# A change to a kernel

A Trainium2 kernel in Tile. Each change is traced through the code before it is run; then its result is given, and at the end why.

## The inputs

From the reference program:

~~~python
D_MODEL = 1024
BATCH = 1
SEQ = 1024
DEPTH = 2
N_META = 16
N_A_LAYERS = DEPTH // 2
N_B_LAYERS = DEPTH - N_A_LAYERS
POOL_WINDOWS = (2, 4, 8, 16)
N_POOL_GROUPS = len(POOL_WINDOWS)
POOL_GROUP_DIM = D_MODEL // N_POOL_GROUPS
HEAD_DIM = 64
N_Q_HEADS = D_MODEL // HEAD_DIM
N_KV_HEADS = max(1, N_Q_HEADS // 8)
GROUP = N_Q_HEADS // N_KV_HEADS
ATTN_DIM = N_Q_HEADS * HEAD_DIM
KV_DIM = N_KV_HEADS * HEAD_DIM
WINDOW = 128
BLOCK = 128
N_BUCKETS = 32
MAX_DISTANCE = 128
D_FF = (((8 * D_MODEL + 2) // 3 + 255) // 256) * 256
EPS = 1e-6
PAD_FRONT = (-N_META) % BLOCK
kernel_name = "yoco_pool_swa_sink_hybrid"
_drawn_inputs = setup_inputs
def setup_inputs(seed: int = 0) -> dict:
    key = jax.random.key(seed)
    ks = jax.random.split(key, 24)
    f32 = jnp.float32
    def nrm(k, shape, scale):
        return jax.random.normal(k, shape, f32) * scale
    def gain(k, shape):
        return jnp.ones(shape, f32) + 0.05 * jax.random.normal(k, shape, f32)
    return {
        "x": nrm(ks[0], (BATCH, SEQ, D_MODEL), 1.0),
        "meta_tokens": nrm(ks[1], (N_META, D_MODEL), 1.0),
        "norm_mix_pre": gain(ks[2], (DEPTH, D_MODEL)),
        "norm_mix_post": gain(ks[3], (DEPTH, D_MODEL)),
        "norm_ffn_pre": gain(ks[4], (DEPTH, D_MODEL)),
        "norm_ffn_post": gain(ks[5], (DEPTH, D_MODEL)),
        "pool_w": nrm(ks[6], (N_A_LAYERS, N_POOL_GROUPS, POOL_GROUP_DIM, POOL_GROUP_DIM), POOL_GROUP_DIM ** -0.5),
        "pool_scale": gain(ks[7], (N_A_LAYERS, D_MODEL)) + 0.05 * jax.random.normal(ks[8], (N_A_LAYERS, D_MODEL), f32),
        "kv_norm": gain(ks[9], (D_MODEL,)),
        "w_k": nrm(ks[10], (D_MODEL, KV_DIM), D_MODEL ** -0.5),
        "b_k": nrm(ks[11], (KV_DIM,), 0.02),
        "w_v": nrm(ks[12], (D_MODEL, KV_DIM), D_MODEL ** -0.5),
        "b_v": nrm(ks[13], (KV_DIM,), 0.02),
        "w_q": nrm(ks[14], (N_B_LAYERS, D_MODEL, ATTN_DIM), D_MODEL ** -0.5),
        "b_q": nrm(ks[15], (N_B_LAYERS, ATTN_DIM), 0.02),
        "w_o": nrm(ks[16], (N_B_LAYERS, ATTN_DIM, D_MODEL), ATTN_DIM ** -0.5),
        "b_o": nrm(ks[17], (N_B_LAYERS, D_MODEL), 0.02),
        "sinks": nrm(ks[18], (N_B_LAYERS, N_Q_HEADS), 0.5),
        "rel_bias": nrm(ks[19], (N_BUCKETS, N_Q_HEADS), 0.3),
        "w_gate_up": nrm(ks[20], (DEPTH, D_MODEL, 2 * D_FF), D_MODEL ** -0.5),
        "w_down": nrm(ks[21], (DEPTH, D_FF, D_MODEL), D_FF ** -0.5),
    }
def setup_inputs(seed=0):
    import zlib
    import numpy as np
    out = dict(_drawn_inputs(seed))
    spreads = {}
    factors = {'b_k': 44.238, 'b_q': 5.253, 'sinks': 8.0}
    for name, (base, spread) in spreads.items():
        noise = np.random.default_rng([zlib.crc32(name.encode()), seed]).standard_normal(out[name].shape)
        drawn = base * np.exp(spread * noise) if base else spread * noise
        out[name] = __import__('jax').numpy.asarray(drawn.astype(out[name].dtype))
    for name, factor in factors.items():
        out[name] = (out[name] * factor).astype(out[name].dtype)
    return out
~~~

## The kernel

This version passes the check below. Parts that the changes do not touch are left out, as marked.

~~~python
import math
from contextlib import ExitStack
import concourse.bass as bass
import concourse.tile as tile
from concourse import mybir
from concourse.masks import make_identity
from concourse._compat import with_exitstack
F32 = mybir.dt.float32
F32R = mybir.dt.float32r
AF = mybir.ActivationFunctionType
ALU = mybir.AluOpType
P = 128
D = 1024
NK = D // P
L = 1040
NMETA = 16
DFF = 2816
NF = DFF // P
NH = 16
EPS = 1e-6
NEG = -1.0e30
WINDOWS = (2, 4, 8, 16)
CA = ((0, 528, 264), (528, 512, 512))
CB = ((16, 512, 512), (528, 512, 512))
C3 = float(3.0 * 2.0 ** (-2.0 / 3.0))
LNA = float(math.log(2.0) / -3.0)
(V_PRE0, V_POST0, V_FPRE0, V_FPOST0, V_KV, V_PRE1, V_POST1, V_FPRE1, V_FPOST1,
 V_SCALE, V_BO, V_BQ) = (8 * i for i in range(12))
V_BK, V_BV, V_SINK, NV = 96, 97, 98, 114
EW = 368
E_FROM, E_TO = 112, 256
BW = 240
WARM = 38
BASES = (0, 240, 480, 720, 800)
SQ_BUFS = 3
TAIL_POOL = ((0, 2, 4, 6), (0, 2, 4, 6), (1, 4))
TAIL_SUMMED = (8, 0)
TAIL_LAG = (1, 5, 0)
TAIL_AHEAD = (0, 0, 1)
SQUARE_DVE = ((0, 1),)
LO_POOL = ((1, 1), (2, 1))
MBAND_ENG = 'vggg'
TAIL = (slice(0, 256), slice(256, 512))
Q_FIRST = (12, 12)
ON_DVE = ("S2", "A22")
AHEAD = 2
FILL = (0.6, 3.8, 0.4)
FILL_S = 2.0
NORM_ENG = 'vvvg'
FILL_0 = (2.0, 4.0)
@with_exitstack
def trunk(ctx, tc, x_tok, x_ch, w_gu, w_dn, w_qkv, w_o, w_pool, vecs, bias, band, mband, out):
    nc = tc.nc
    PSUM = bass.MemoryType.PSUM
    cnt = [0]
    def name(s):
        cnt[0] += 1
        return f"{s}_{cnt[0]}"
    def pool(nm, bufs, side="left", space=None):
        kw = {} if space is None else {"space": space}
        if space is None:
            kw["side"] = side
        return tc.tile_pool(name=nm, bufs=bufs, reuse_waits="tile", **kw)
    dram = ctx.enter_context(tc.tile_pool(name="dram", bufs=1, space=bass.MemoryType.DRAM))
# ... lines 65 to 70 left out
    nrp = ctx.enter_context(pool("nrp", 1))
    ctx.enter_context(tc.manual_schedule(engines={nc.tensor.engine}))
    xs, actd, held_d = {}, {}, {}
    for st in range(3):
        for c in range(2):
            xs[st, c] = dram.tile([P, NK, CA[c][1]], F32, name=f"xs{st}{c}")
    for layer, ch in enumerate((CA, CB)):
        for c in range(2):
            actd[layer, c] = dram.tile([P, NF, ch[c][1]], F32, name=f"act{layer}{c}")
        held_d[layer] = dram.tile([P, Q_FIRST[layer], 2, ch[0][1]], F32, name=f"held{layer}")
    vec = const.tile([P, NV], F32, name="vec")
    nc.sync.dma_start(vec, vecs)
    nvec = const.tile([P, NV], F32, name="nvec")
    nc.vector.tensor_scalar(nvec, vec, -1.0, None, op0=ALU.mult)
    ones = const.tile([P, P], F32, name="ones")
    nc.vector.memset(ones, 1.0 / D)
    ident = const.tile([P, P], F32, name="ident")
    make_identity(nc, ident)
    epsb = const.tile([P, 1], F32, name="epsb")
    nc.vector.memset(epsb, EPS)
    lnab = const.tile([P, 1], F32, name="lnab")
# ... lines 92 to 94 left out
    def step():
        try:
            passed.append(next(background[0]))
        except StopIteration:
            background.pop(0)
            passed.clear()
    def tick(k=1):
        for _ in range(k):
            if background:
                step()
    def drain(mark=None):
        while background and (mark is None or mark not in passed):
            step()
    def push(gen):
        background.append(gen)
        return gen
    def drain_to(gen):
        while any(g is gen for g in background):
            step()
    def lnexp_table(after):
        ld = nc.scalar.preload_act_table_set("natural_log_exp_and_others")
        if after is not None:
            tc.add_manual_dep(ld.ins, after.ins.name,
                              mybir.DependencyInfo(mybir.DependencyClass.NoSync, mybir.DependencyReason.DATA),
                              reason="table for the norm")
        return ld
    def banks_of(newbank, n, s):
        return [(newbank()[:, :s], slice(i, i + s)) for i in range(0, n, s)]
    def mm3(ps, wh, wl, xh, xl, first, last):
        for a, b, st, sp in ((wh, xh, first, False), (wh, xl, False, False), (wl, xh, False, last)):
            for t, sl in ps:
                nc.tensor.matmul(t, a, b[:, sl], start=st, stop=sp)
    def split(hi, lo, src, eng=None):
        nc.scalar.copy(hi, src)
        (eng or nc.vector).tensor_tensor(lo, src, hi.bitcast(F32), op=ALU.subtract)
    def load_w(src, gain=None, pl=None, tag="w8", eng=None):
        w = (pl or wp).tile([P, 2, 1024], F32R, tag=tag, name=name("w8"))
        raw = rawp.tile([P, 1024], F32, tag="raw", name=name("raw"))
        nc.sync.dma_start(raw, src)
        if gain is not None:
            k = gain.shape[-1]
            v = raw.rearrange("p (k n) -> p k n", k=k)
            nc.gpsimd.tensor_tensor(v, v, gain.unsqueeze(2).to_broadcast([P, k, 1024 // k]), op=ALU.mult)
        split(w[:, 0], w[:, 1], raw, eng or nc.gpsimd)
        return w
    def rstd(msrc, n, h, dst, after):
        l = tmp.tile([P, n], F32, tag="sq", name=name("l"), bufs=SQ_BUFS)
        with tc.issue_after(lnexp_table(after).ins):
            for m, sl in msrc:
                nc.scalar.activation(l[:, sl], m, AF.Ln, bias=epsb)
            nc.scalar.activation(l, l, AF.Exp, bias=lnab, scale=-0.5)
        for m, sl in msrc:
            nc.vector.scalar_tensor_tensor(out=h[:, sl], in0=m, scalar=EPS, in1=l[:, sl], op0=ALU.add, op1=ALU.mult)
        nc.vector.tensor_tensor(h, h, l, op=ALU.mult)
        nc.vector.scalar_tensor_tensor(out=dst, in0=h, scalar=-C3, in1=l, op0=ALU.add, op1=ALU.mult)
    def mean_bc(ps, src, first=True, last=True):
        for t, sl in ps:
            mi = nc.tensor.matmul(t, ones, src[:, sl], start=first, stop=last)
        return mi
    class Squares:
        def __init__(self, n, s, newbank, eng=None, summed=None):
            self.n, self.s, self.newbank, self.eng = n, s, newbank, eng
            self.summed = (NK if summed is None else summed) if eng is not None else 0
            self.acc = tmp.tile([P, n], F32, tag="acc", name=name("acc"))
            self.k, self.wait, self.ps = 0, [], None
        def add(self, src):
            if self.summed and self.k == 0:
                nc.scalar.activation(self.acc, src, AF.Square)
            else:
                q = tmp.tile([P, self.n], F32, tag="sq", name=name("sq"), bufs=SQ_BUFS)
                nc.scalar.activation(q, src, AF.Square)
                if self.k < self.summed:
                    self.eng.tensor_tensor(self.acc, self.acc, q, op=ALU.add)
                else:
                    self.wait.append((q, self.k))
# ... lines 170 to 172 left out
        def start(self):
            if self.ps is None:
                self.ps = banks_of(self.newbank, self.n, self.s)
                if self.summed:
                    self.mi = mean_bc(self.ps, self.acc, True, self.summed == NK)
        def pop(self):
            self.start()
            q, k = self.wait.pop(0)
            self.mi = mean_bc(self.ps, q, k == 0, k == NK - 1)
        def mean(self):
            self.start()
            while self.wait:
                self.pop()
            return self.ps, self.mi, self.acc
    def whole(hi, lo):
        return lambda m: (hi[:, m], lo[:, m])
    def halves(t0, t1):
        return lambda m: ((t0, t1)[m // 4][:, m % 4], (t0, t1)[m // 4][:, 4 + m % 4])
    def split_x(dst, m, src, gpre, hi_eng="a"):
        hi, lo = dst(m)
        if gpre is None:
            if hi_eng == "v":
                nc.vector.tensor_copy(hi, src)
            else:
                nc.scalar.copy(hi, src)
            nc.vector.tensor_tensor(lo, src, hi.bitcast(F32), op=ALU.subtract)
        else:
            g = vec[:, gpre + m:gpre + m + 1]
# ... lines 201 to 204 left out
            nc.vector.scalar_tensor_tensor(out=lo, in0=src, scalar=g, in1=hi.bitcast(F32),
                                           op0=ALU.mult, op1=ALU.subtract)
    def follow(ins, prev):
        if prev is not None:
            tc.add_manual_dep(ins.ins, prev.ins.name,
                              mybir.DependencyInfo(mybir.DependencyClass.NoSync, mybir.DependencyReason.DATA),
                              reason="order of the blocks")
    def post_norm(sq, lag, y, cols, gpost, xsrc, xdst, pre_nr=None, nr_out=None, dst=None, gpre=None,
# ... lines 213 to 216 left out
        ps, mi, h = sq.mean()
        R = nrp.tile([P, n], F32, tag="R", name=name("R"))
        if pre_nr is None:
            rstd(ps, n, h, R, mi)
        else:
# ... lines 222 to 224 left out
            mi = nc.vector.tensor_tensor(R, R, pn, op=ALU.mult)
            rstd([(R, slice(0, n))], n, h, R, mi)
            nc.vector.tensor_tensor(R, R, pn, op=ALU.mult)
        for _ in range(lag_r):
# ... lines 229 to 232 left out
        prev, xl, late = None, {}, []
        op = ALU.subtract if pre_nr is None else ALU.add
        pairs = [(k, k + 4) if comb else (2 * k, 2 * k + 1) for k in range(4)]
        sl = [slice(a, b + 1, b - a) for a, b in pairs]
        def finish(z):
            k, i = divmod(z, 2)
# ... lines 239 to 247 left out
            if nr_out is not None:
                sq2.add(x)
            if i:
                nc.sync.dma_start(xdst[:, sl[k], cols], xl[k])
# ... lines 252 to 254 left out
        for z in range(NK):
            k, i = divmod(z, 2)
            m = pairs[k][i]
            if i == 0:
                if res is None:
                    xl[k] = xlp.tile([P, 2, n], F32, tag="xl", name=name("xl"))
# ... lines 261 to 282 left out
    def combine(k, x, gpre, n, X, x0):
        n0 = x0.shape[-1]
        g1 = xlp.tile([P, 2, n0], F32, tag="xl", name=name("g1"))
        g0 = xlp.tile([P, 2, n0], F32, tag="xl", name=name("g0"))
# ... lines 287 to 293 left out
        def out(w, src):
            split(X[w][:, k], X[w][:, 4 + k], src)
        nc.vector.tensor_tensor(g0[:, 0], g1[:, 0], g0[:, 0], op=ALU.subtract)
        out("T1", g0[:, 0])
        nc.vector.tensor_tensor(g1[:, 0], g1[:, 1], g1[:, 0], op=ALU.subtract)
        out("T3", g1[:, 0])
        out("B22", g1[:, 1])
        nc.vector.tensor_tensor(g1[:, 1], g1[:, 1], g0[:, 0], op=ALU.subtract)
        out("T2", g1[:, 1])
        nc.vector.tensor_tensor(g0[:, 1], g0[:, 1], g1[:, 1], op=ALU.subtract)
        out("T4", g0[:, 1])
    def load_x(dst, src, n, gpre, hi_eng="a"):
        for m in range(NK):
            if m % 2 == 0:
                xl = xlp.tile([P, 2, n], F32, tag="xl", name=name("xl"))
                nc.sync.dma_start(xl, src[:, m:m + 2])
            split_x(dst, m, xl[:, m % 2], gpre, hi_eng)
            yield
    def newbig(n, dt=F32R):
        return big.tile([P, NK, n], dt, tag="big", name=name("big"))
    def nr_tile(store, c, n):
        def f():
            store[c] = nrp.tile([P, n], F32, tag=f"nr{c}", name=name("nr"))
            return store[c]
        return f
    def gate_up(layer, chunks, X, nr, bank, extra, before, finish):
# ... lines 320 to 322 left out
        ring = [wp.tile([P, 2, 2, 512], F32R, tag="w8", name=name("ring")) for _ in range(4)]
        slots = [t[:, i] for t in ring for i in range(2)]
        def sv(t):
            return t[:, :n0].rearrange("p (a b) -> p a b", a=ns)
        def prod(b, w, x, first):
            for k in range(4):
                for z, (i, j) in enumerate(((0, 0), (0, 1), (1, 0))):
                    for a in range(ns):
                        nc.tensor.matmul(b[:, a, :s], w[:, i, k * P:k * P + P], X[x][:, 4 * j + k, a * s:a * s + s],
                                         start=first and k == 0 and z == 0, stop=k == 3 and z == 2,
                                         skip_group_check=not first)
                if k % 2:
                    tick()
        def raw_block(q, k2):
            raw = rawp.tile([P, 1024], F32, tag="raw", name=name("raw"))
            nc.sync.dma_start(raw, w_gu[layer, q, k2])
            return raw
        def gate0(b, t):
            nc.vector.tensor_tensor(sv(t), b[:, :, :s], sv(nr[0]), op=ALU.mult)
            nc.scalar.activation(t, t, AF.Silu, scale=-1.0)
# ... lines 343 to 345 left out
        def fetch(q, k2):
            if q < NF:
                if q % 2 == 0:
                    held_raw[q, k2] = raw_block(q, k2)
                else:
                    held_raw[q, k2] = more[:, k2]
                    nc.sync.dma_start(more[:, k2], w_gu[layer, q, k2])
        def raws(q):
            Q = blocks[q]
            if Q.w is None:
                G, U = held_raw.pop((q, 0)), held_raw.pop((q, 1))
                s1, s2 = (tmp.tile([P, 512], F32, tag="sq", name=name(x), bufs=SQ_BUFS) for x in ("s1", "s2"))
                A11, A12, A21, A22 = G[:, :512], G[:, 512:], U[:, :512], U[:, 512:]
                v(s1, A21, A22, op=ALU.add)
                v(A21, A11, A21, op=ALU.subtract)
                v(s2, A22, A21, op=ALU.subtract)
                Q.w = {"A11": A11, "A12": A12, "A22": A22, "S1": s1, "S2": s2, "S3": A21}
            return Q.w
        def operand(q, what):
            src = what() if callable(what) else raws(q)["S2" if what == "S4" else what]
            w = slots[count[0] % len(slots)]
            count[0] += 1
            split(w[:, 0], w[:, 1], src, nc.vector if what in ON_DVE else nc.gpsimd)
            if what == "S2":
                v(src, raws(q)["A12"], src, op=ALU.subtract)
            if what == ("A12" if q >= nfirst else "S2"):
                fetch(q + 2, 0)
            elif what == "A22":
                fetch(q + 2, 1)
            return w
        v = nc.vector.tensor_tensor
        count = [0]
        def run(jobs):
            ready = []
            for t, (_, _, job) in enumerate(jobs):
                while len(ready) < min(len(jobs), t + len(slots) - 1):
                    q, what, _ = jobs[len(ready)]
                    ready.append(operand(q, what))
                job(ready[t])
        def first(qs):
            jobs = []
            def p1(q):
                def job(w):
                    Q = blocks[q] = Block()
                    Q.b = bank()
                    prod(Q.b, w, "B11", True)
                    Q.s1 = tmp.tile([P, n0], F32, tag="tmp", name=name("s1"))
                    nc.scalar.copy(sv(Q.s1), Q.b[:, :, :s])
                    nc.sync.dma_start(held_d[layer][:, q, 0], Q.s1)
                return job
            def p2(q):
                def job(w):
                    Q = blocks[q]
                    prod(Q.b, w, "B21", False)
                    if q == 0:
                        finish()
                    t0 = tmp.tile([P, n0], F32, tag="tmp", name=name("t0"))
                    gate0(Q.b, t0)
                    nc.sync.dma_start(held_d[layer][:, q, 1], t0)
                return job
# ... lines 406 to 411 left out
            def weights(t):
                if t % 2 == 0:
                    pair[0] = rawp.tile([P, 2, 512], F32, tag="raw", name=name("raw"))
                    for i in range(2):
                        q, half, _ = jobs[t + i]
                        nc.sync.dma_start(pair[0][:, i], w_gu[layer, q, 0, :, 512 * half:512 * half + 512])
                return pair[0][:, t % 2]
            return [(q, lambda t=t: weights(t), job) for t, (q, half, job) in enumerate(jobs)]
        def steps(q):
            Q = blocks[q] = Block()
            Q.w, full = None, q >= Q_FIRST[layer]
            def held():
                Q.st = xlp.tile([P, 2, n0], F32, tag="xl", name=name("st"))
                Q.s1, Q.t0 = Q.st[:, 0], Q.st[:, 1]
            def p6(w):
                if not full:
                    held()
                    nc.sync.dma_start(Q.st, held_d[layer][:, q])
                Q.u2 = tmp.tile([P, n0], F32, tag="acc", name=name("u2"))
                Q.u3 = tmp.tile([P, n0], F32, tag="tmp", name=name("u3"))
                Q.b2 = bank()
                prod(Q.b2, w, "T2", True)
                v(sv(Q.u2), Q.b2[:, :, :s], sv(Q.s1), op=ALU.add)
            def p1(w):
                held()
                Q.b1 = bank()
                prod(Q.b1, w, "B11", True)
                nc.scalar.copy(sv(Q.s1), Q.b1[:, :, :s])
            def p2(w):
                prod(Q.b1, w, "B21", False)
                gate0(Q.b1, Q.t0)
            def p5(w):
                Q.b3 = bank()
                prod(Q.b3, w, "T1", True)
                v(sv(Q.u3), Q.b3[:, :, :s], sv(Q.u3), op=ALU.add)
            def p7(w):
                prod(Q.b2, w, "T3", False)
                v(sv(Q.u3), Q.b2[:, :, :s], sv(Q.s1), op=ALU.add)
            def p4(w):
                prod(Q.b2, w, "T4", False)
                v(sv(Q.s1), Q.b2[:, :, :s], sv(Q.s1), op=ALU.add)
                v(Q.s1, Q.s1, Q.t0, op=ALU.mult)
                nc.sync.dma_start(ad[0][:, q], Q.s1)
            def p3(w):
                prod(Q.b3, w, "B22", False)
                v(sv(Q.u2), Q.b3[:, :, :s], sv(Q.u2), op=ALU.add)
                t1, a1 = Q.u2[:, :n1], Q.u3[:, :n1]
                nc.gpsimd.tensor_tensor(t1, t1, nr[1], op=ALU.mult)
                nc.scalar.activation(t1, t1, AF.Silu, scale=-1.0)
                v(a1, a1, t1, op=ALU.mult)
                nc.sync.dma_start(ad[1][:, q], a1)
# ... lines 463 to 473 left out
        more = wp.tile([P, 2, 1024], F32, tag="w8", name=name("more"))
# ... lines 475 to 486 left out
    def down(layer, chunks, passes, newd, wd, a2, ar, done):
        z = [0]
        def wt():
            z[0] += 1
            return (wd if z[0] % 3 == 0 else wp).tile([P, 2, 1024], F32R, tag="w8", name=name("w8"))
        for c, cols, ms, late, latek in passes:
# ... lines 493 to 495 left out
            def mm(m, k):
                if m not in held:
                    held[m] = banks_of(newd, n, s)
                a, w = kept[k]
                o = (m - ms[0]) * P
                mm3(held[m], w[:, 0, o:o + P], w[:, 1, o:o + P], a[:, 0], a[:, 1], k == 0, k == NF - 1)
            for k in range(NF):
                nw = len(ms) * P
                w = wt()
                raw = rawp.tile([P, nw], F32, tag="raw", name=name("raw"))
                nc.sync.dma_start(raw, w_dn[layer, k * P:(k + 1) * P, ms[0] * P:ms[0] * P + nw])
                split(w[:, 0, :nw], w[:, 1, :nw], raw, nc.gpsimd)
                a = a2.tile([P, 2, n], F32R, tag="a2", name=name("a2"))
                at = ar.tile([P, n], F32, tag="ar", name=name("ar"))
# ... lines 510 to 524 left out
    def newbank():
        return cur["bank"]()
    y1p = pool("y1A", 1, "right")
    y1pool = y1p.__enter__()
    with pool("y0A", 1, "right") as y0pool, pool("wdA", 2, "right") as wd, pool("actA", 2) as actp, \
            pool("ppaA", 4, space=PSUM) as ppa, pool("ppdA", 4, space=PSUM) as ppd:
        def newa():
            return ppa.tile([P, 512], F32, tag="a", name=name("a"))
        def newd():
            return ppd.tile([P, 512], F32, tag="d", name=name("d"))
        cur["bank"] = newd
        lnexp_table(None)
        warm = newa()
        for i in range(WARM):
            nc.tensor.matmul(warm[:, :P], ones, ones, start=True, stop=True)
        E = actp.tile([P, 4, EW], F32R, tag="act", name="E")
        nb = 4 * (E_TO - E_FROM)
        first = y0pool.tile([P, nb + 2048], F32, tag="y", name="first")
        Ef = first[:, :nb].rearrange("p (g n) -> p g n", g=4)
        xtb = first[:, nb:].rearrange("p (i n) -> p i n", i=2)
        nc.gpsimd.memset(E.bitcast(F32), 0.0)
        E0 = xlp.tile([P, 4, BW], F32R, tag="xl", name="E0")
        nc.vector.memset(E0.bitcast(F32), 0.0)
        xta = y1pool.tile([P, 4, 1024], F32, tag="y", name="xta")
        M, xb, xt, ph, plo = [], {}, {}, {}, {}
        def token_load(i, h):
            k = 2 * i + h
            t0 = BASES[i] - NMETA + P * h
            xt[i, h] = raw = xta[:, k % 6] if k % 6 < 4 else xtb[:, k % 6 - 4]
            if t0 < 0:
                nc.vector.memset(raw[:NMETA], 0.0)
                nc.sync.dma_start(raw[NMETA:], x_tok[:P - NMETA, :])
            else:
                nc.sync.dma_start(raw, x_tok[t0:t0 + P, :])
        def token_block(i, h):
            xb[i, h] = (wd if i == 0 else wp).tile([P, 2, 1024], F32R, tag="w8", name=name("xr"))
            hi, lo = xb[i, h][:, 0], xb[i, h][:, 1]
            raw = xt[i, h]
            sc = const.tile([P, 4], F32, tag="sc", name=name("sc"), bufs=4)
            if (i, h) in SQUARE_DVE:
                nc.vector.tensor_tensor_reduce(out=hi, in0=raw, in1=raw, scale=1.0, scalar=0.0, op0=ALU.mult,
                                               op1=ALU.add, accum_out=sc[:, 0:1])
            else:
                nc.scalar.activation(hi, raw, AF.Square, accum_out=sc[:, 0:1])
            nc.vector.tensor_scalar(sc[:, 1:2], sc[:, 0:1], 1.0 / D, EPS, op0=ALU.mult, op1=ALU.add)
            nc.scalar.activation(sc[:, 2:3], sc[:, 1:2], AF.Ln)
            nc.scalar.activation(sc[:, 2:3], sc[:, 2:3], AF.Exp, bias=lnab, scale=-0.5)
            nc.vector.tensor_tensor(sc[:, 1:2], sc[:, 1:2], sc[:, 2:3], op=ALU.mult)
            nc.vector.tensor_tensor(sc[:, 1:2], sc[:, 1:2], sc[:, 2:3], op=ALU.mult)
            nc.vector.scalar_tensor_tensor(out=sc[:, 3:4], in0=sc[:, 1:2], scalar=-C3, in1=sc[:, 2:3],
                                           op0=ALU.add, op1=ALU.mult)
            if (i, h) in LO_POOL:
                nc.vector.tensor_scalar(raw, raw, sc[:, 3:4], None, op0=ALU.mult)
# ... lines 578 to 580 left out
            nc.vector.scalar_tensor_tensor(out=lo, in0=raw, scalar=sc[:, 3:4], in1=hi.bitcast(F32),
                                           op0=ALU.mult, op1=ALU.subtract)
        def band_window(i, ticks=False):
            o0, o1 = BASES[i], BASES[i] + BW
            if i == 4:
                o0 += BW - (o1 - BASES[i - 1] - BW)
            for cb in range(NK):
                g, cs = cb // 2, slice(cb * P, (cb + 1) * P)
                ps = newd()[:, :BW]
                terms = []
# ... lines 591 to 593 left out
                if i == 0:
                    x0 = xb[0, 0]
                    terms += [(x0[:32, 0, cs], M[g][:, 0]), (x0[:32, 1, cs], M[g][:, 0]), (x0[:32, 0, cs], M[g][:, 1])]
                for z, (a, b) in enumerate(terms):
                    nc.tensor.matmul(ps, a, b, start=z == 0, stop=z == len(terms) - 1)
                for c in range(2):
                    a, b = max(o0, CA[c][0]), min(o1, CA[c][0] + CA[c][1])
                    if a < b:
                        sl = slice(a - CA[c][0], b - CA[c][0])
                        split(ph[c][:, cb, sl], plo[c][:, cb, sl], ps[:, a - BASES[i]:b - BASES[i]])
                if ticks:
                    tick()
        def pool_linear(c, ph, plo, y, wps, sq):
            _, n, s = CA[c]
            for m in range(NK):
                g, nb = m // 2, m % 2
                ps = banks_of(newa, n, s)
                for kc in range(2):
                    o = ((g % 2) * 2 + kc) * 256 + nb * P
                    w = wps[g // 2]
                    mm3(ps, w[:, 0, o:o + P], w[:, 1, o:o + P], ph[:, 2 * g + kc], plo[:, 2 * g + kc],
                        kc == 0, kc == 1)
                for t, sl in ps:
                    nc.scalar.activation(y[:, m, sl], t, AF.Copy, scale=vec[:, V_SCALE + m:V_SCALE + m + 1])
                sq.add(y[:, m])
                tick()
        for h in range(2):
            token_load(0, h)
        nc.sync.dma_start(Ef, band)
        for q in range(2):
            mf = xlp.tile([32, 2, 2, BW], F32, tag="xl", name=name("mf"))
            nc.sync.dma_start(mf, mband[:, 2 * q:2 * q + 2])
            for g in range(2):
                mr = tmp.tile([32, 2, BW], F32R, tag=("tmp", "acc")[q], name=name("mr"))
# ... lines 628 to 655 left out
        y0 = y0pool.tile([P, NK, 528], F32, tag="y", name="yp0")
        sq = Squares(528, 264, newa, nc.gpsimd)
        pool_linear(0, ph[0], plo[0], y0, wps, sq)
        X = {"B11": newbig(528), "B21": newbig(528)}
        chain[0] = push(post_norm(sq, 4, y0, slice(0, 528), V_POST0, x_ch[:, :, 0:528], xs[0, 0], None,
                                  nr_tile(nr, 0, 528), halves(X["B11"], X["B21"]), V_FPRE0, bank2=newbank, lag_r=5,
                                  lag2=12, hi_eng="v"))
        band_window(3, True)
        band_window(4, True)
        y1 = y1pool.tile([P, NK, 512], F32, tag="y", name="yp1")
# ... lines 666 to 669 left out
    with pool("x2A", 1, "right") as p2, pool("x1A", 1, "right") as p1, pool("x3A", 1, "right") as p3, \
            pool("pguA", 4, space=PSUM) as pgu:
        def bank_a():
            return pgu.tile([P, 2, 512], F32, tag="g", name=name("g"))
        cur["bank"] = lambda: bank_a()[:, 0]
        for t, pl in (("T2", p2), ("T1", p1), ("T3", p3)):
            X[t] = pl.tile([P, NK, 528], F32R, tag="x", name=name(t))
        X["B22"], X["T4"] = newbig(528), newbig(528)
        chain[1] = push(post_norm(sq, 4, y1, slice(0, 512), V_POST0, x_ch[:, :, 528:], xs[0, 1], None,
                                  nr_tile(nr, 1, 512), None, V_FPRE0, pace=4, comb=(X, xs[0, 0])))
        gate_up(0, CA, X, nr, bank_a, lambda: y1pool.tile([P, 4096], F32R, tag="y", name="extra"),
                lambda: None, lambda: drain_to(chain[0]))
    y1p.__exit__(None, None, None)
    with pool("arA", 3, "right") as ar, pool("a2A", 4, "right") as a2, pool("wdA2", 2, "right") as wd, \
            pool("pdnA", 8, space=PSUM) as pdn:
        def newd():
            return pdn.tile([P, 512], F32, tag="d", name=name("d"))
        cur["bank"] = newd
        def done_a(c, cols, ms, held):
            n = CA[c][1]
# ... lines 690 to 698 left out
            for m in ms:
                for i, (t, sl) in enumerate(held[m]):
                    if (m + i) % 2:
                        nc.vector.tensor_copy(y[:, m, sl], t)
                    else:
                        nc.scalar.copy(y[:, m, sl], t)
            for m in ms:
                sqa[c].add(y[:, m])
            if c == 0 and ms[-1] == NK - 1:
                xa[0] = (newbig(n), newbig(n))
                chain[2] = push(post_norm(sqa[0], 1, y, slice(0, n), V_FPOST0, xs[0, 0], xs[1, 0], nr[0],
                                          nr_tile(nra, 0, n), whole(*xa[0]), lag2=100, pace=2))
        down(0, CA, ((0, slice(0, 528), range(4), 0, 1), (0, slice(0, 528), range(4, 8), 0, 1),
                     (1, slice(0, 512), range(8), 2, 3)), newd, wd, a2, ar, done_a)
        drain("x")
    wpb = []
    with pool("wdB", 2, "right") as wd, pool("wpb", 1, "right") as wpb_, pool("att", 2) as att, pool("pp_mm", 3, space=PSUM) as pp_mm, pool("pp_o", 1, space=PSUM) as pp_o, \
# ... lines 716 to 718 left out
        def bank(tag):
            return banks[tag].tile([P, 512], F32, tag=tag, name=name(tag))
        def spare(z):
            return wpb[0] if z else wp
        def newmm():
            return bank("mm")
        def newt():
            return bank("t")
        cur["bank"] = newt
        sqa[1].newbank = newmm
        background.append(post_norm(sqa[1], 2, ya_ffn[1], slice(0, 512), V_FPOST0, xs[0, 1], xs[1, 1], nr[1],
                                    nr_tile(nra, 1, 512), lag2=6))
        KK = big.tile([P, 2, 2, L], F32R, tag="big", name="KK")
        V = att.tile([P, 2, 2, 6 * P], F32R, tag="V", name="V", bufs=1)
        w_order = []
        def w_load():
            if w_order:
                src, g = w_order.pop(0)
                w_ahead.append(load_w(src, None if g is None else vec[:, g:g + NK], wd))
        def w_next():
            w = w_ahead.pop(0)
            w_load()
            return w
        def kv_evac(c, which, i, ps):
            t0, n, s = CA[c]
            sl = slice(i * s, (i + 1) * s)
            gsl = slice(t0 + i * s, t0 + (i + 1) * s)
            if which == 0:
                t = tmp.tile([P, s], F32, tag="tmp", name=name("kt"))
                nc.vector.tensor_tensor(t, ps, nra[c][:, sl], op=ALU.mult)
                nc.vector.tensor_scalar(t, t, nvec[:, V_BK:V_BK + 1], 0.125, op0=ALU.add, op1=ALU.mult)
                for kv in range(2):
                    src = t[64 * kv:64 * kv + 64]
                    own = KK[64 * kv:64 * kv + 64, kv, 0, gsl]
                    nc.scalar.copy(own, src)
                    nc.scalar.copy(KK[64 - 64 * kv:128 - 64 * kv, kv, 0, gsl], src)
                    for q in range(2):
                        nc.vector.tensor_tensor(KK[64 * q:64 * q + 64, kv, 1, gsl], src, own.bitcast(F32),
                                                op=ALU.subtract)
            else:
                if i == 0:
                    vts[c] = att.tile([P, n], F32, tag="vt", name=name("vt"), bufs=1)
                vT = vts[c]
                nc.vector.tensor_tensor(vT[:, sl], ps, nra[c][:, sl], op=ALU.mult)
                nc.scalar.activation(vT[:, sl], vT[:, sl], AF.Identity, scale=-1.0, bias=vec[:, V_BV:V_BV + 1])
        def kv_proj(c):
            t0, n, s = CA[c]
            hi, lo = xa[c]
            held = []
            for which in range(2):
                w = kvw[c, which] if c == 0 else w_next()
                for i in range(n // s):
                    sl = slice(i * s, (i + 1) * s)
                    ps = bank("s" if c == 0 and which == 0 else "mm")[:, :s]
                    for k in range(NK):
                        mm3([(ps, slice(0, s))], w[:, 0, k * P:(k + 1) * P], w[:, 1, k * P:(k + 1) * P],
                            hi[:, k, sl], lo[:, k, sl], k == 0, k == NK - 1)
                        if c == 0 and (2 * which + i, k) == (1, 1):
                            drain_to(chain[2])
                        if k % 4 == 3 and k < NK - 1:
                            yield 12 * s * 0.00042
                    held.append((c, which, i, ps))
                    while held and c in nra:
                        kv_evac(*held.pop(0))
                    yield 12 * s * 0.00042
        vts = {}
        def v_block(c, j):
            a = 0 if j == 0 else NMETA + P * (j - 1)
            rows = NMETA if j == 0 else P
            r = 64 + P * (j % 5)
            ps = bank("t")
            nc.tensor.transpose(ps[:rows, :P], vts[c][:, a - CA[c][0]:a - CA[c][0] + rows], ident)
            pv = ps[:rows, :P].rearrange("p (k d) -> p k d", k=2)
            hv = V[:rows, :, 0, r:r + 64]
            nc.scalar.copy(hv, pv)
            nc.vector.tensor_tensor(V[:rows, :, 1, r:r + 64], pv, hv.bitcast(F32), op=ALU.subtract)
        units = [(c, hg) for c in range(2) for hg in range(4)]
        nu = len(units)
        qs, os_, ya, bs, st, sqo = {}, {}, {}, {}, {}, {}
        def q_proj(u):
            c, hg = units[u]
            hi, lo = xa[c]
            o = NMETA if c == 0 else 0
            sl = slice(o, o + 512)
            q = None
            for j in range(2):
                w = w_next()
                ps = bank("mm")
                for k in range(NK):
                    mm3([(ps, slice(0, 512))], w[:, 0, k * P:(k + 1) * P], w[:, 1, k * P:(k + 1) * P], hi[:, k, sl],
                        lo[:, k, sl], k == 0, k == NK - 1)
                    if k % 2 and k < NK - 1:
                        yield 1.28
                t = tmp.tile([P, 512], F32, tag="tmp", name=name("qt"))
                nc.vector.tensor_tensor(t, ps, nra[c][:, sl], op=ALU.mult)
                if q is None:
                    qs[u] = q = spare(u in (2, 4, 6)).tile([P, 4, 512], F32R, tag="w8", name=name("qs"))
                m = 2 * hg + j
                for e in range(2):
                    hs, ls = slice(64 * e, 64 * e + 64), slice(64 - 64 * e, 128 - 64 * e)
                    nb = nvec[hs, V_BQ + m:V_BQ + m + 1]
                    nc.scalar.activation(q[hs, 2 * j + e], t[hs], AF.Identity, bias=nb)
                    nc.vector.scalar_tensor_tensor(out=q[ls, 2 * j + e], in0=t[hs], scalar=nb,
                                                   in1=q[hs, 2 * j + e].bitcast(F32), op0=ALU.add, op1=ALU.subtract)
                yield 1.28
        def o_proj(u):
            c, hg = units[u]
            if hg == 0:
                ya[c] = newbig(512, F32)
            o, y = os_[u], ya[c]
            if hg == 3:
                sqo[c] = Squares(512, 512, newmm, nc.vector)
            for half in range(2):
                w = w_next()
                for i in range(4):
                    m = 4 * half + i
                    ps = bank("mm")
                    for j in range(2):
                        ws = slice((4 * j + i) * P, (4 * j + i + 1) * P)
                        mm3([(ps, slice(0, 512))], w[:, 0, ws], w[:, 1, ws], o[:, 0, j], o[:, 1, j], j == 0, j == 1)
                    if hg == 0:
                        nc.scalar.activation(y[:, m], ps, AF.Identity, bias=vec[:, V_BO + m:V_BO + m + 1])
                    else:
                        nc.vector.tensor_tensor(y[:, m], ps, y[:, m], op=ALU.add)
                    if hg == 3:
                        sqo[c].add(y[:, m])
                    yield 1.28
            if u == 3:
                background.append(post_norm(sqo[0], 2, ya[0], slice(0, 512), V_POST1, *res[0], None,
                                            nr_tile(nr, 0, 512), lag2=20))
        def window(blk):
            u, b = divmod(blk, 4)
            c, hg = units[u]
            g = 4 * c + b
            q0 = NMETA + P * g
            w0, nw = (0, 144) if g == 0 else (q0 - P, 256)
            return u, b, c, hg, g, w0, nw
        def scores(blk):
            u, b, c, hg, g, w0, nw = window(blk)
            kv = hg // 2
            q, bt = qs[u], bs[u]
            p = att.tile([P, 4, 256], F32, tag="p", name=name("p"), bufs=AHEAD + 1)
            sm = att.tile([P, 5, 4], F32, tag="sm", name=name("sm"), bufs=4)
            mx, nm, su, es, ri = (sm[:, i] for i in range(5))
            sk = vec[:, V_SINK + 4 * hg:V_SINK + 4 * hg + 4]
            for j in range(2):
                ps = bank("s")
                for e in range(2):
                    hd = 2 * j + e
                    for hl in range(2):
                        nc.tensor.matmul(ps[:, 256 * e:256 * e + nw], q[:, hd, P * b:P * b + P],
                                         KK[:, kv, hl, w0:w0 + nw], start=hl == 0, stop=hl == 1)
                for e in range(2):
                    hd = 2 * j + e
                    nc.vector.tensor_tensor_reduce(out=p[:, hd, :nw], in0=ps[:, 256 * e:256 * e + nw],
                                                   in1=bt[:, hd, 256 - nw:], scale=1.0,
                                                   scalar=NEG, op0=ALU.add, op1=ALU.max,
                                                   accum_out=mx[:, hd:hd + 1])
            nc.vector.tensor_tensor(mx, mx, sk, op=ALU.max)
            nc.vector.tensor_scalar(nm, mx, -1.0, None, op0=ALU.mult)
            nc.vector.tensor_tensor(es, sk, nm, op=ALU.add)
            for hd in range(4):
                nc.scalar.activation(p[:, hd, :nw], p[:, hd, :nw], AF.Exp, bias=nm[:, hd:hd + 1],
                                     accum_out=su[:, hd:hd + 1])
            nc.scalar.activation(es, es, AF.Exp)
            nc.vector.tensor_tensor(su, su, es, op=ALU.add)
            nc.vector.reciprocal(ri, su)
            for hd in range(4):
                if NORM_ENG[hd] == "a":
                    nc.scalar.activation(p[:, hd, :nw], p[:, hd, :nw], AF.Copy, scale=ri[:, hd:hd + 1])
                else:
                    e = nc.vector if NORM_ENG[hd] == "v" else nc.gpsimd
                    e.tensor_scalar(p[:, hd, :nw], p[:, hd, :nw], ri[:, hd:hd + 1], None, op0=ALU.mult)
            st[blk] = p
        def probs_t(blk):
            u, b, c, hg, g, w0, nw = window(blk)
            p = st.pop(blk)
            pT = (wpb[0] if wpb else wp).tile([P, 2, 2, 512], F32R, tag="pT" if wpb else "w8", name=name("pT"))
            for k, (r, o) in enumerate(((nw - P, 0), (P, nw - P))):
                ps = bank("t")
                for i, hd in enumerate((0, 2, 1, 3)):
                    nc.tensor.transpose(ps[:r, i * P:(i + 1) * P], p[:, hd, o:o + r], ident)
                split(pT[:r, 0, k], pT[:r, 1, k], ps[:r])
            st[blk] = pT
        def weighted(blk):
            u, b, c, hg, g, w0, nw = window(blk)
            kv = hg // 2
            pT = st.pop(blk)
            po = bank("o")
            i = 0
            for k in range(2):
                r = (nw - P, P)[k]
                vb = (g + k) % 5
                for e in range(2):
                    vo = 64 + P * vb if e == 0 else P * vb
                    es_ = slice(256 * e, 256 * e + 256)
                    for vh, ph_ in ((0, 0), (0, 1), (1, 0)):
                        nc.tensor.matmul(po[:, :256], V[:r, kv, vh, vo:vo + P], pT[:r, ph_, k, es_],
                                         start=i == 0, stop=i == 11)
                        i += 1
            if b == 0:
                os_[u] = spare(u == 7).tile([P, 2, 2, 512], F32R, tag="w8", name=name("oT"))
            o = os_[u]
            pv = po[:, :256].rearrange("p (j t) -> p j t", j=2)
            hv = o[:, 0, :, P * b:P * b + P]
            nc.scalar.copy(hv, pv)
            nc.vector.tensor_tensor(o[:, 1, :, P * b:P * b + P], pv, hv.bitcast(F32), op=ALU.subtract)
        res = [(xs[1, 0][:, :, NMETA:], xs[2, 0][:, :, NMETA:]), (xs[1, 1], xs[2, 1])]
        fillers = []
        credit = [0.0]
        def fill(t):
            credit[0] += t
            while credit[0] > 0 and fillers:
                try:
                    credit[0] -= next(fillers[0])
                    tick()
                except StopIteration:
                    fillers.pop(0)
            credit[0] = min(credit[0], 0.0)
        def bias_load(u):
            bs[u] = att.tile([P, 4, 256], F32, tag="bias", name=name("bias"))
            hg = units[u][1]
            nc.sync.dma_start(bs[u], bias[:, 4 * hg:4 * hg + 4, :])
        bias_load(0)
        bias_load(1)
        order = {0: ("q1", "q2"), 1: ("q3", "o0"), 2: ("k1", "q4", "o1"), 3: ("q5", "o2"), 4: ("q6", "o3"),
                 5: ("q7", "o4"), 6: ("o5",), 7: ("o6",)}
        for f in [f for u in range(nu) for f in order[u]] + ["o7"]:
            hg = units[int(f[1])][1]
            for i in range(2):
                w_order.append({"q": (w_qkv[2 * hg + i], V_PRE1), "o": (w_o[2 * hg + i], None),
                                "k": (w_qkv[8 + i], V_KV)}[f[0]])
        w_load()
        def first_v():
            for hl in range(2):
                nc.gpsimd.memset(V[:, :, hl].rearrange("p k (a b) -> p k a b", b=P)[:, :, :, 0:64].bitcast(F32), 0.0)
            for j, t in enumerate(q_proj(0)):
                if 0 < j < 6:
                    v_block(0, j - 1)
                yield t
# ... lines 959 to 967 left out
        for u in range(nu):
            for b in range(4):
# ... lines 970 to 982 left out
                if blk == 28:
                    drain()
                    X = {"B11": newbig(512), "B21": newbig(512)}
# ... lines 986 to 999 left out
    with pool("x2B", 1, "right") as p2, pool("x1B", 1, "right") as p1, pool("x3B", 1, "right") as p3, \
            pool("x4B", 1, "right") as p4, pool("pguB", 8, space=PSUM) as pgu:
        def bank_b():
            return pgu.tile([P, 1, 512], F32, tag="g", name=name("g"))
        cur["bank"] = lambda: bank_b()[:, 0]
        for t, pl in (("T2", p2), ("T1", p1), ("T3", p3), ("T4", p4)):
            X[t] = pl.tile([P, NK, 512], F32R, tag="x", name=name(t))
        X["B22"] = newbig(512)
        sqo[1].newbank = newbank
        chain[1] = push(post_norm(sqo[1], 2, ya[1], slice(0, 512), V_POST1, *res[1], None, nr_tile(nr, 1, 512),
                                  None, V_FPRE1, bank2=newbank, pace=4, comb=(X, res[0][1])))
        gate_up(1, CB, X, nr, bank_b, lambda: newbig(512).rearrange("p a b -> p (a b)"),
                lambda: None, lambda: None)
    with pool("arB", 3, "right") as ar, pool("a2B", 4, "right") as a2, pool("wdB2", 2, "right") as wd, \
            pool("pdnB", 8, space=PSUM) as pdn:
        def newd():
            return pdn.tile([P, 512], F32, tag="d", name=name("d"))
        cur["bank"] = newd
        yb, rx, sqb = {}, {}, {}
        def done_b(c, cols, ms, held):
# ... lines 1020 to 1024 left out
            parts = (cols,) if c == 0 else TAIL
            for j, part in enumerate(parts):
                i, n = c + j, part.stop - part.start
                if i not in sqb:
                    sqb[i] = Squares(n, n, newbank, nc.vector if i < 2 else nc.gpsimd, (8, 4, 4)[i])
                for m in ms:
# ... lines 1031 to 1033 left out
                    else:
                        nc.scalar.copy(y[:, m, part], t[:, part])
                    sqb[i].add(y[:, m, part])
                if ms[-1] == NK - 1:
                    background.append(post_norm(sqb[i], TAIL_LAG[i], y, part, V_FPOST1, None, o, nr[c], res=rx[c],
                                                on_pool=TAIL_POOL[i], ahead=TAIL_AHEAD[i]))
            if c and ms[-1] == NK - 1:
                drain()
        down(1, CB, ((0, slice(0, 512), range(8), 0, 1), (1, slice(0, 512), range(4), 0, 1),
                     (1, slice(0, 512), range(4, 8), 0, 1)), newd, wd, a2, ar, done_b)
        drain()
def _bucket(d):
    if d < 16:
        return d
    v = math.log(d / 16.0) / math.log(8.0) * 16.0
    return min(31, 16 + int(v))
def _shape_constants():
    import numpy as np
    band = np.zeros((P, 4, E_TO - E_FROM), np.float32)
    mband = np.zeros((32, 4, 2, BW), np.float32)
    for gi, w in enumerate(WINDOWS):
        for t in range(P):
            x = P + t - NMETA - E_FROM
            band[t, gi, x:x + w] = -1.0 / w
            band[t, gi, x] += 1.0
        more = np.zeros((32, BW), np.float64)
# ... lines 1060 to 1068 left out
def kernel(**inputs):
# ... lines 1070 to 1072 left out
    I = {k: np.asarray(v) for k, v in inputs.items()}
    c = np.ascontiguousarray
    hs = np.concatenate([I["meta_tokens"], I["x"][0]], axis=0)
    band, mband = _shape_constants()
    def col(v):
        return v.reshape(-1, P).T
    vecs = np.concatenate(
        [col(I["norm_mix_pre"][0]), col(I["norm_mix_post"][0]), col(I["norm_ffn_pre"][0]), col(I["norm_ffn_post"][0]),
         col(I["kv_norm"]), col(I["norm_mix_pre"][1]), col(I["norm_mix_post"][1]), col(I["norm_ffn_pre"][1]),
         col(I["norm_ffn_post"][1]), col(I["pool_scale"][0]), col(I["b_o"][0]), col(I["b_q"][0]),
         col(I["b_k"]), col(I["b_v"]), np.tile(I["sinks"][0][None, :], (P, 1))], axis=1)
    def kblocks(w):
        n = w.shape[1] // P
        return c(w.reshape(NK, P, n, P).transpose(2, 1, 0, 3).reshape(n, P, NK * P))
# ... lines 1087 to 1093 left out
    bk = np.array([_bucket(int(v)) for v in range(P)])[np.clip(d, 0, P - 1)]
    bias = np.where(ok[:, None, :], I["rel_bias"][bk].transpose(0, 2, 1), np.float32(NEG))
    arrays = {
        "x_tok": hs, "x_ch": hs.T.reshape(NK, P, L).transpose(1, 0, 2), "w_gu": w_gu, "w_dn": I["w_down"],
        "w_qkv": w_qkv, "w_o": w_o, "w_pool": w_pool, "vecs": vecs, "bias": bias, "band": band,
        "mband": mband,
    }
    arrays = {k: c(v, dtype=np.float32) for k, v in arrays.items()}
    nc = _bacc.Bacc("TRN2", target_bir_lowering=False, num_devices=1)
    args = [nc.dram_tensor(k, v.shape, mybir.dt.from_np(v.dtype), kind="ExternalInput").ap() for k, v in arrays.items()]
    args.append(nc.dram_tensor("out", (P, NK, 1024), F32, kind="ExternalOutput").ap())
# ... lines 1105 to 1110 left out
~~~

## The check

Each version is built for the chip and then run in the instruction-level simulator with its race detector on. The run must end, and the outputs must be finite and agree with the reference within bounds. A version can fail by a data race, a semaphore race, a deadlock, NaN or inf, wrong values, a read of memory that it has not written, or a refusal by the build. The simulator fills memory that was never written with NaN and refuses most reads of bytes that still belong to an earlier tile. Tile gives a tile its slot at its first write; tiles of one tag take their slots in the order in which the code first writes them, while other ready work may be reordered; a deadlock over slots is found when the kernel is built.

## Change 1, to the kernel above

~~~diff
--- before.py
+++ after.py
@@ -814,12 +814,10 @@
                 if q is None:
                     qs[u] = q = spare(u in (2, 4, 6)).tile([P, 4, 512], F32R, tag="w8", name=name("qs"))
                 m = 2 * hg + j
-                for e in range(2):
-                    hs, ls = slice(64 * e, 64 * e + 64), slice(64 - 64 * e, 128 - 64 * e)
-                    nb = nvec[hs, V_BQ + m:V_BQ + m + 1]
-                    nc.scalar.activation(q[hs, 2 * j + e], t[hs], AF.Identity, bias=nb)
-                    nc.vector.scalar_tensor_tensor(out=q[ls, 2 * j + e], in0=t[hs], scalar=nb,
-                                                   in1=q[hs, 2 * j + e].bitcast(F32), op0=ALU.add, op1=ALU.subtract)
+                nb = nvec[:, V_BQ + m:V_BQ + m + 1]
+                nc.scalar.activation(q[:, j], t, AF.Identity, bias=nb)
+                nc.vector.scalar_tensor_tensor(out=q[:, 2 + j], in0=t, scalar=nb, in1=q[:, j].bitcast(F32),
+                                               op0=ALU.add, op1=ALU.subtract)
                 yield 1.28
         def o_proj(u):
             c, hg = units[u]
@@ -861,16 +859,17 @@
             sm = att.tile([P, 5, 4], F32, tag="sm", name=name("sm"), bufs=4)
             mx, nm, su, es, ri = (sm[:, i] for i in range(5))
             sk = vec[:, V_SINK + 4 * hg:V_SINK + 4 * hg + 4]
+            se = [bank("s"), bank("s")]
             for j in range(2):
-                ps = bank("s")
+                for z, (ql, kl) in enumerate(((0, 0), (0, 1), (1, 0))):
+                    for e in range(2):
+                        hs = slice(64 * e, 64 * e + 64)
+                        nc.tensor.matmul(se[e][:, 256 * j:256 * j + nw], q[hs, 2 * ql + j, P * b:P * b + P],
+                                         KK[hs, kv, kl, w0:w0 + nw], start=z == 0, stop=z == 2)
+            for j in range(2):
                 for e in range(2):
                     hd = 2 * j + e
-                    for hl in range(2):
-                        nc.tensor.matmul(ps[:, 256 * e:256 * e + nw], q[:, hd, P * b:P * b + P],
-                                         KK[:, kv, hl, w0:w0 + nw], start=hl == 0, stop=hl == 1)
-                for e in range(2):
-                    hd = 2 * j + e
-                    nc.vector.tensor_tensor_reduce(out=p[:, hd, :nw], in0=ps[:, 256 * e:256 * e + nw],
+                    nc.vector.tensor_tensor_reduce(out=p[:, hd, :nw], in0=se[e][:, 256 * j:256 * j + nw],
                                                    in1=bt[:, hd, 256 - nw:], scale=1.0,
                                                    scalar=NEG, op0=ALU.add, op1=ALU.max,
                                                    accum_out=mx[:, hd:hd + 1])
~~~

### Trace

1. The diff, hunk by hunk.
- Hunk 1 (`q_proj`): the `for e` loop goes. One ScalarE `activation` writes `q[:, j]` (hi) and one VectorE `scalar_tensor_tensor` writes `q[:, 2 + j]` (lo), both over 128 partitions, with bias `nvec[:, V_BQ + m]`. The tile `q` keeps shape `[P, 4, 512]` F32R and tag `w8`.
- Hunk 2 (`scores`): two PSUM tiles of tag `"s"` are taken at the top as `se`. Per `j` there are six matmuls with 64-partition operands `q[hs, 2*ql + j]` and `KK[hs, kv, kl]`, written to `se[e][:, 256*j : 256*j + nw]`. All eight... the count is checked in step 4. The four `tensor_tensor_reduce` now run after all matmuls and read `se[e][:, 256*j:...]`.

2. Layout of `q`. Before: `q[hs, 2j+e]` held the hi of head e and `q[ls, 2j+e]` its lo, so one 128-row contraction gave (qh + ql)·K. After: slot j holds hi and slot 2+j holds lo, with head 2j+e on partitions 64e..64e+63, as `t` holds it from the 128-column projection. `j = 0` writes slots 0 and 2, `j = 1` writes slots 1 and 3, so all four slots are written on all 128 partitions before `scores` reads them. The scalar column is `V_BQ + m` with m = 2hg + j; the last is hg = 3, j = 1: 88 + 7 = 95, below `V_BK` = 96. The values equal the old ones, since `nvec[hs, ...]` was a slice of the same column. `in0=t`, `in1=q[:, j]` and `nb` all start at partition 0. The lo op reads `q[:, j]` after ScalarE writes it, a read-after-write on one tile that Tile tracks.

3. Is `KK[hs, kv, kl]` written on both halves? In `kv_evac`: `nc.scalar.copy(own, src)` fills `KK[64kv:64kv+64, kv, 0]`, the next copy fills the other half with the same `src`, and `for q in range(2)` fills `KK[64q:64q+64, kv, 1]` on both halves. Thus for kv = 0 and kv = 1, hi and lo exist on partitions 0..63 and 64..127. The columns `w0:w0+nw` are unchanged: g = 0 gives 0:144, g = 4 gives q0 = 528 and 400:656, g = 7 gives q0 = 912 and 784:1040 = L. No unwritten byte is read.

4. The products. Each j has 3 values of z times 2 of e, so 6 matmuls per j and 12 per block; the "eight" of step 1 was the old count (2 × 2 × 2). For j = 0, e = 0: z = 0 takes `q[0:64, 0]`·`KK[0:64, kv, 0]` (qh·kh), z = 1 takes `q[0:64, 0]`·`KK[.., 1]` (qh·kl), z = 2 takes `q[0:64, 2]`·`KK[.., 0]` (ql·kh). For j = 1, e = 1: slots 1, 1, 3 on partitions 64..127. The old sum also held ql·kl; that term is a product of two residuals, second order in the rounding of F32R. With `b_k` scaled by 44.238 (about 0.9) and `b_q` by 5.253 (about 0.1), q and k stay of order one, so the dropped term is far below the kept ones. Head mapping: `hd = 2j + e` reads `se[e]` at columns 256j, where that head was written. `bt[:, hd]`, `mx[:, hd]` are unchanged.

5. Operand legality. lhsT is `[64, 128]`, rhs is `[64, nw]`, both start at partition 64e, output is `[128, nw]` from PSUM partition 0. The Trainium skill, "TensorE: Matmul & The Clock Gate", states that the row tile position must match where lhsT and rhs start in SBUF, at 0, 32, 64 or 96; both start at 0 or both at 64. Output columns: 0:256 and 256:512 (0:144 and 256:400 for g = 0), inside one 512-column bank. The contraction of 64 rows with F32R operands is new; the Trainium skill does not say that float32r forbids a row tile, so this stays an open but unsupported risk of refusal.

6. Row tiles and banks. The Trainium skill, "PSUM — Partial Sum Buffer", warns that two TensorE writes from different row tiles into one bank and quadrant collide. Here row tile 0 (e = 0) writes only `se[0]` and row tile 64 (e = 1) writes only `se[1]`; the two tiles are live together and hold different banks. Across blocks: could the next block's `se[0]` land in the bank that held `se[1]`? A new tile gets that slot only after the release of the old tile, which follows its VectorE reads, which follow its matmuls. A row-0 write into that bank is therefore ordered after the row-64 writes by semaphores, not by queue position alone.

7. Accumulation bits. Order in bank `se[0]`: j = 0 z = 0 (start), z = 1, z = 2 (stop), then j = 1 z = 0 (start), z = 1, z = 2. The interleaved e = 1 matmuls go to the other bank. The same page states that `first_mm` clears bits over the bank, not data. The j = 0 group is closed before the j = 1 start clears its bits, and its data in columns 0:nw is only read afterwards. The old code had the same shape, two closed groups per bank, but the closing fact is that no matmul without start touches columns 0:256 after the second start.

8. Slots of tag `"s"`. Two tiles must now be live at once: `se[0]` is first written at j = 0, `se[1]` immediately after, and `se[0]` is written again at j = 1, so PE needs both before either can be released. The pool line for `"s"` is left out (lines 716 to 718). Printed: `pp_mm` 3, `pp_o` 1, leaving at most 4 banks for `"s"` and `"t"`. The printed `kv_proj` bears on this: for c = 0, which = 0, i = 0 takes `bank("s")`, and `held` is not evacuated until `c in nra`; `drain_to(chain[2])` comes at `(2*which + i, k) == (1, 1)`, after the k = 0 and k = 1 matmuls of the second `"s"` tile. If `nra[0]` is not yet set at the end of i = 0, two `"s"` tiles are live there with PE in manual order, which needs two slots. The placement of the drain points to two slots, without proving it. With two: block n+1 waits for the reduces of block n, which depend only on block n's matmuls, `bt` and a slot of `p`. `p` has AHEAD + 1 = 3 slots and its first write comes after the same block's matmuls as before; between them only further matmuls of the same block now stand. No cycle forms.

9. Engine neighbours. VectorE reads `se[e]` only after the last matmul into it in program order, so the bank tracker orders PE write before read; no later write enters that tile. Two VectorE reads of one bank are on one engine. The removed loop carried no explicit waits; the removed cross-quadrant `scalar_tensor_tensor` forms go with it. SBUF use is unchanged.

10. Weighing. No certain fault was found. The riskiest new access is the interleaved pair of row-tiled F32R matmuls, closed by `se = [bank("s"), bank("s")]` with index `se[e]`, one bank per row tile. Remaining doubts are a single `"s"` slot (deadlock) and a refusal of 64-row F32R matmuls, neither shown by the printed lines. The version is expected to pass.

Verdict before the run: it passes the check (chance of passing: 82 in 100).

### Result

The version passed the check. It also gave the right result on a Trainium2 chip.

## Why change 1 passed

A near version failed with a data race:

~~~text
PsumBankConflict: PSUM bank conflict (core 0): PE WRITE(s_789_8730) and the earlier PE WRITE(s_789_8730) both use PSUM bank 4, partitions 0-31, and nothing orders them: the earlier instruction is PE instruction #5821 and engine PE is only synchronized with PE instructions through #5780. PSUM collision: two Tensor Engine matmuls from different row tiles (stationary operands at SBUF partitions 0 and 64, tiling mode 64x128) write the same PSUM bank quadrant (partitions 0-127 and 0-127) without ordering. The PE array runs different row tiles of one tiling mode concurrently; on trn2 this is NRT error 1004 (PSUM_COLLISION) at 4 or more fp32 columns per matmul and silently wrong sums at 1-2 columns [cut]
~~~

From that version to this one:

~~~diff
--- before.py
+++ after.py
@@ -860,14 +860,15 @@
             mx, nm, su, es, ri = (sm[:, i] for i in range(5))
             sk = vec[:, V_SINK + 4 * hg:V_SINK + 4 * hg + 4]
+            se = [bank("s"), bank("s")]
             for j in range(2):
-                ps = bank("s")
-                for e in range(2):
-                    hs = slice(64 * e, 64 * e + 64)
-                    for z, (ql, kl) in enumerate(((0, 0), (0, 1), (1, 0))):
-                        nc.tensor.matmul(ps[:, 256 * e:256 * e + nw], q[hs, 2 * ql + j, P * b:P * b + P],
+                for z, (ql, kl) in enumerate(((0, 0), (0, 1), (1, 0))):
+                    for e in range(2):
+                        hs = slice(64 * e, 64 * e + 64)
+                        nc.tensor.matmul(se[e][:, 256 * j:256 * j + nw], q[hs, 2 * ql + j, P * b:P * b + P],
                                          KK[hs, kv, kl, w0:w0 + nw], start=z == 0, stop=z == 2)
+            for j in range(2):
                 for e in range(2):
                     hd = 2 * j + e
-                    nc.vector.tensor_tensor_reduce(out=p[:, hd, :nw], in0=ps[:, 256 * e:256 * e + nw],
+                    nc.vector.tensor_tensor_reduce(out=p[:, hd, :nw], in0=se[e][:, 256 * j:256 * j + nw],
                                                    in1=bt[:, hd, 256 - nw:], scale=1.0,
                                                    scalar=NEG, op0=ALU.add, op1=ALU.max,
~~~

The change makes the score matmuls contract over 64 rows: `q[hs, 2 * ql + j, ...]` and `KK[hs, kv, kl, ...]` start at partition 0 for `e = 0` and at 64 for `e = 1`, which are two row tiles. The deciding rule is in the Trainium skill, "PSUM — Partial Sum Buffer", and the message agrees with it: TensorE writes from different row tiles of one tiling mode must not use one bank and quadrant at once, and queue order does not keep them apart.

The near version took `ps = bank("s")` per `j` and wrote both heads into it at `ps[:, 256 * e:256 * e + nw]`. Its message names two PE writes to `s_789_8730`, bank 4, with "stationary operands at SBUF partitions 0 and 64", likely the `e = 0` and `e = 1` matmuls. Disjoint columns did not help. The original kernel wrote that same `ps` slice safely because its operands `q[:, hd, ...]` spanned all 128 partitions, one tile.

This version holds through `se = [bank("s"), bank("s")]` and the output `se[e][:, 256 * j:256 * j + nw]`: each row tile keeps its own tile, and `j` picks the columns. The `j = 0` group stops before the `j = 1` start clears the bank's bits, which leaves its data. The chip run gave the right result.

The trace in hindsight. Step 6 decided it: one bank per row tile, the very point on which the near version failed. Step 1's "All eight..." is false for the changed code: 2 × 3 × 2 = 12 matmuls per block, as step 4 corrected. Step 8 rested on the left-out pool line for `"s"`, and its support from `kv_proj` on a guess about when `nra[0]` is set. Its "depend only on" is also false: the reduces write `mx` too, so they need a slot of `sm`, which has four. Step 4's size of the dropped ql·kl term was an estimate. The result settles the doubts: two `"s"` tiles can be live without deadlock, the 64-row F32R matmuls build and gave the right result on the chip, and the values stay within bounds without ql·kl.

To carry over. When a change slices matmul operands so that they start at different partitions (0 and 64 here), check that each row tile writes its own PSUM tile. Disjoint columns of one bank and TensorE queue order do not keep them apart.
